# A change to a kernel

A Trainium2 kernel in raw Bass. Each change is traced through the code before it is run; then its result is given, and at the end why.

## The inputs

From the reference program:

~~~python
D_MODEL = 1024
BATCH = 1
SEQ = 1024
DEPTH = 1
DEC_BATCH = 8
DEC_SEQ = 4
PAST_LEN = 512
PAGE_SIZE = 128
N_META = 16
MIX_WIDTH = D_MODEL
POOL_WIDTH = MIX_WIDTH // 2
POOL_WINDOWS = (2, 4, 8, 16)
POOL_GROUP = POOL_WIDTH // len(POOL_WINDOWS)
POOL_HIST = max(POOL_WINDOWS) - 1
ATTN_WIDTH = MIX_WIDTH - POOL_WIDTH
HEAD_DIM = 64
N_HEADS = ATTN_WIDTH // HEAD_DIM
SB_BLOCK = 128
SB_BIAS_HI = -2.0
SB_BIAS_LO = -9.0
N_GROUPS = 4
EXPERTS_PER_GROUP = 8
N_EXPERTS = N_GROUPS * EXPERTS_PER_GROUP
TOP_K = 2
D_EXPERT = D_MODEL // 2
MOE_BLOCK = 64
EPS = 1e-6
kernel_name = 'hymba_pool_stickbreak_hmoe_step'
_drawn_inputs = setup_inputs
def setup_inputs(seed: int = 0) -> dict:
    key = jax.random.key(seed)
    ks = jax.random.split(key, 24)
    f32 = jnp.float32
    n_pages = PAST_LEN // PAGE_SIZE
    n_used = DEC_BATCH * n_pages
    n_phys = n_used + n_used // 4
    nrm = lambda k, shape, s: jax.random.normal(k, shape, f32) * s
    page_table = jax.random.permutation(ks[5], n_phys)[:n_used].reshape(DEC_BATCH, n_pages).astype(jnp.int32)
    sb_bias = jnp.broadcast_to(jnp.linspace(SB_BIAS_HI, SB_BIAS_LO, N_HEADS, dtype=f32), (DEPTH, N_HEADS)) + nrm(ks[20], (DEPTH, N_HEADS), 0.05)
    return {
        'x_prompt': nrm(ks[0], (BATCH, SEQ, D_MODEL), 1.0),
        'x_sample': nrm(ks[1], (DEC_BATCH, DEC_SEQ, D_MODEL), 1.0),
        'cache_k': nrm(ks[2], (DEPTH, n_phys, PAGE_SIZE, N_HEADS, HEAD_DIM), 1.0),
        'cache_v': nrm(ks[3], (DEPTH, n_phys, PAGE_SIZE, N_HEADS, HEAD_DIM), 1.0),
        'state_pool': nrm(ks[4], (DEPTH, DEC_BATCH, POOL_HIST, POOL_WIDTH), 1.0),
        'page_table': page_table,
        'meta_tokens': nrm(ks[6], (N_META, D_MODEL), 1.0),
        'norm_mix': 1.0 + nrm(ks[7], (DEPTH, D_MODEL), 0.02),
        'w_in': nrm(ks[8], (DEPTH, D_MODEL, POOL_WIDTH + 3 * ATTN_WIDTH), D_MODEL ** -0.5),
        'g_q': 1.0 + nrm(ks[9], (DEPTH, HEAD_DIM), 0.02),
        'g_k': 1.0 + nrm(ks[10], (DEPTH, HEAD_DIM), 0.02),
        'sb_bias': sb_bias,
        'w_pool': nrm(ks[11], (DEPTH, len(POOL_WINDOWS), POOL_GROUP, POOL_GROUP), POOL_GROUP ** -0.5),
        'pool_scale': 1.0 + nrm(ks[12], (DEPTH, POOL_WIDTH), 0.02),
        'w_out': nrm(ks[13], (DEPTH, MIX_WIDTH, D_MODEL), MIX_WIDTH ** -0.5),
        'norm_ffn': 1.0 + nrm(ks[14], (DEPTH, D_MODEL), 0.02),
        'w_group': nrm(ks[15], (DEPTH, D_MODEL, N_GROUPS), D_MODEL ** -0.5),
        'w_expert': nrm(ks[16], (DEPTH, D_MODEL, N_EXPERTS), D_MODEL ** -0.5),
        'w_gate': nrm(ks[17], (DEPTH, N_EXPERTS, D_MODEL, D_EXPERT), D_MODEL ** -0.5),
        'w_up': nrm(ks[18], (DEPTH, N_EXPERTS, D_MODEL, D_EXPERT), D_MODEL ** -0.5),
        'w_down': nrm(ks[19], (DEPTH, N_EXPERTS, D_EXPERT, D_MODEL), D_EXPERT ** -0.5),
    }
def setup_inputs(seed=0):
    import zlib
    import numpy as np
    out = dict(_drawn_inputs(seed))
    spreads = {}
    factors = {'g_q': 23.775, 'pool_scale': 2.938, 'norm_ffn': 3.341}
    for name, (base, spread) in spreads.items():
        noise = np.random.default_rng([zlib.crc32(name.encode()), seed]).standard_normal(out[name].shape)
        drawn = base * np.exp(spread * noise) if base else spread * noise
        out[name] = __import__('jax').numpy.asarray(drawn.astype(out[name].dtype))
    for name, factor in factors.items():
        out[name] = (out[name] * factor).astype(out[name].dtype)
    return out
~~~

## The kernel

This version passes the check below. Parts that the changes do not touch are left out, as marked.

~~~python
import math
import concourse.bass as bass
from concourse import mybir
F32 = mybir.dt.float32
F32R = mybir.dt.float32r
I32 = mybir.dt.int32
U32 = mybir.dt.uint32
ACT = mybir.ActivationFunctionType
ALU = mybir.AluOpType
AXX = mybir.AxisListType.X
P = 128
D = 1024
# ... lines 13 to 15 left out
DB, DS = 8, 4
TS = DB * DS
T = TP + TS
NT = -(-T // P)
ROWS = [min(P, T - P * t) for t in range(NT)]
LAST = NT - 1
TAILP = TP - P * LAST
H, HD = 8, 64
# ... lines 24 to 30 left out
NPG = PAST // PAGE
EPS = 1e-6
CG = 256
# ... lines 34 to 37 left out
PIECES = [(0, 512), (512, 512), (1024, T - 1024)]
UCOLS = -(-T // 3)
UPIECES = [(UCOLS * i, min(UCOLS, T - UCOLS * i)) for i in range(3)]
NE, NGRP, EPG = 32, 4, 8
F = D // 2
FT = F // P
CAP = 96
OVB = 2 * T // CAP
NBLK = NE + OVB
NOVC = OVB + 3
NCOL = NE + NOVC
OVMAX = -(-T // CAP) - 1
# ... lines 50 to 56 stand in the diff
class Chain:
    def __init__(self, eng, sem):
        self.eng, self.sem, self.n = eng, sem, 0
    def done(self, ins):
        self.n += 1
        ins.then_inc(self.sem, 1)
        return self.n
    def settle(self):
        self.eng.wait_ge(self.sem, self.n)
    def link(self, ins):
        self.done(ins)
        self.settle()
def hybrid_step(nc, x_prompt, x_sample, cache_k, cache_v, state_pool, page_table, meta_tokens,
# ... lines 70 to 84 left out
    PAIR = 64
    PAIRED = PAIR + ROWS[-1]
    HI_COLS, GAP, LO_COLS = slice(0, ROWS[-1]), slice(ROWS[-1], PAIR), slice(PAIR, PAIRED)
# ... lines 88 to 121 left out
    rs, at = place("rs", [P, 2], F32, at)
# ... lines 123 to 125 left out
    lo_sum, _ = place("lo_sum", [ROWS[-1], 2 * CG], F32, at_c)
# ... lines 127 to 160 left out
    NVS = 2
# ... lines 162 to 193 left out
    xmid, at_e = place("xmid", [P, NT, D], F32, at_q)
    w_part = 4 * KT * CG
    OCOLS = [(0, CG), (CG, 2 * CG), (3 * CG, CG)]
    NO = len(OCOLS)
    at_o = [at_m + 512, at_e, at_m + 512 + w_part]
    wo_raw = [place(f"wo_raw{n}", [P, KT, OCOLS[n][1]], F32, at_o[n])[0] for n in range(NO)]
# ... lines 200 to 202 left out
    for n in range(1, NO):
        for lst, nm in ((wo_hi, "wo_hi"), (wo_lo, "wo_lo")):
            tns, at = place(f"{nm}{n}", [P, KT, OCOLS[n][1]], F32R, at)
# ... lines 206 to 216 left out
    xg, xeT, yo = [], [], []
    at = at_e + size
    for i in range(2):
        tns, at = place(f"xg{i}", [P, D], F32, at)
        xg.append(tns)
# ... lines 222 to 242 left out
    gffn, at = place("gffn", [P, D], F32, at_u)
    nT = [place(f"nT{i}", [P, KT, P], F32, at_e + 4 * D * i)[0] for i in range(2)]
# ... lines 245 to 258 left out
    def slot_tables(q):
        lo, n = BATCHES[q][0], BATCHES[q][1] - BATCHES[q][0]
        if q < 2:
            return row_oh[:, :, 0:n, :], rhs[:, :, 0:n, :]
        at = lo - BATCHES[2][0]
        return late_oh[:, :, at:at + n, :], late_rhs[:, :, at:at + n, :]
    (before, ones, io_row, io4, io8, jt, tok, io_slot, gmx, goh, gex, gw, oh, mx, gt, rk, rsum, eb, bsum) = table(at_a, at_ss, (
        ("before", [P, P], F32), ("ones", [P, P], F32), ("io_row", [P, P], F32), ("io4", [P, NGRP], F32),
        ("io8", [P, EPG], F32), ("jt", [P, OVMAX], F32), ("tok", [P, NT], F32), ("io_slot", [P, CAP], F32), ("gmx", [P, NT], F32),
        ("goh", [P, NT, NGRP], F32), ("gex", [P, NT, NGRP], F32), ("gw", [P, NT], F32), ("oh", [P, 2, NT, EPG], F32),
        ("mx", [P, 2, NT], F32), ("gt", [P, 2, NT], F32), ("rk", [P, 2, NT], F32),
        ("rsum", [P, NT], F32), ("eb", [P, NT, NE], F32), ("bsum", [P, NT, NE], F32)))
# ... lines 271 to 304 left out
    TAIL = units.index((LAST, 0))
    def o_ps(t):
        return bank[:, 6 + tiles.index(t) % 2, :].rearrange("p (c n) -> p c n", n=P)
# ... lines 308 to 367 left out
    def smp_out(part, g, rows):
        lo = PAIR * part + TAILP + SQ * DS * g
# ... lines 370 to 375 left out
    def sem(name):
        return nc.alloc_semaphore(name)
# ... lines 378 to 386 left out
    s_xs = sem("x_normed")
# ... lines 388 to 391 left out
    s_lt = sem("last_tile_low_products_copied")
# ... lines 393 to 442 left out
    s_qz = sem("q_spread")
    s_wold = [sem(f"w_out_loaded{n}") for n in range(NO)]
    s_woh = sem("w_out_hi_ready")
    s_wol = sem("w_out_lo_ready")
    s_xr = [sem(f"residual_loaded{t}") for t in range(NT)]
    s_wo = sem("w_out_product")
    s_xm = sem("residual_added")
    s_wr = sem("router_weights_loaded")
    s_wg = sem("router_gain_applied")
    s_tbl = sem("router_tables_ready")
# ... lines 453 to 458 stand in the diff
    s_lgp = sem("logits_product")
    s_lg = sem("logits_ready")
    s_nst = [sem(f"rows_stored{i}") for i in range(2)]
    s_yst = sem("residual_stored")
    s_gx = sem("group_shifted")
    s_ge = sem("group_exp")
    s_eb = sem("experts_marked")
    s_rkp = sem("ranks_product")
    s_ohr = sem("slot_one_hots")
    s_tbp = sem("tables_product")
# ... lines 469 to 504 left out
    def v_steps(t):
        return [steps.index(("v", half, t)) for half in range(2)]
# ... lines 507 to 509 left out
    ends = [steps.index(("v", 0, LAST)) + 1] + [NT * n for n in range(2, 7)] + [NS + NUS // 2, NS + NUS]
    wsteps = [(0, t) for t in tiles] + [(n, t) for t in range(NT) for n in (1, 2)]
    obank = [0, 1, 2, 3, 4, 5, 0, 1, 2, 3] + [s % 3 for s in range(9, len(wsteps) - 1)]
# ... lines 513 to 516 left out
    def tile_done(t):
        return wsteps.index((NO - 1, t)) + 1
    def out_ps(s):
        return bank[:, obank[s], 0:OCOLS[wsteps[s][0]][1]]
# ... lines 521 to 524 left out
    def norm_ps(t):
        return bank[:, 4:6, :].rearrange("p b (c n) -> p (b c) n", n=P)
    def wide_ps(s):
        return bank[:, (4, 5, 2, 3)[s - NS] if s < NS + 4 else 4 + (s - NS) % 2, :]
    def pool_ps(g, piece):
        n = [n for n, pieces in enumerate(pool_slots) if (g, piece) in pieces][0]
        at = ROWS[-1] * pool_slots[n].index((g, piece))
        turn = tiles.index(units[pool_from + n - 2][0])
# ... lines 533 to 535 left out
    k_scr = nc.dram_tensor("k_scr", [DB, NPG, PAGE, AW], F32).ap()
    v_scr = nc.dram_tensor("v_scr", [DB, NPG, PAGE, AW], F32).ap()
# ... lines 538 to 574 left out
    assert not {parts.index((NE - 1, j)) % NWS for j in range(3)} & set(OVER[0])
    def slot_of(b, i, j):
        return parts.index((b, j)) % NWS if type(b) is int else OVER[i][j]
# ... lines 578 to 587 left out
    def loaded(b, i, j):
        turns = {len([c for c in range(3 * NE) if c % NWS == n]) for n in OVER[i]}
        assert type(b) is int or len(turns) == 1
        return 16 * (parts.index((b, j)) // NWS + 1) if type(b) is int else 8 * (b - i) + 16 * (max(turns) + 1 - NE // 2)
# ... lines 592 to 613 left out
    with nc.allow_non_contiguous_dma(reason="small vectors and broadcasts"), blk as block:
        @block.sync
        def _(sp):
# ... lines 617 to 637 left out
            def copy_page(n):
                src, dst = ((cache_k, k_scr), (cache_v, v_scr))[n // (DB * NPG)]
                b, j = n // NPG % DB, n % NPG
                page = sp.value_load(pt_sb[0:1, b * NPG + j:b * NPG + j + 1], min_val=0, max_val=cache_k.shape[0] - 1)
                sp.dma_start(dst[b, j].rearrange("(a p) d -> a p d", a=1),
                             src[bass.ds(page, 1), :, :, :].rearrange("a p h d -> a p (h d)")).then_inc(s_cp, 16)
            def load_v_up(t):
                if t >= NVS:
                    sp.wait_ge(s_dv, t - NVS + 1)
                dst, loaded = v_up[t % NVS], s_vup[t % NVS]
                if t == 0:
                    sp.dma_start(dst[1:16, :], v_all[0:15, :]).then_inc(loaded, 16)
                    sp.dma_start(dst[16:P, :], v_all[15:P - 1, :]).then_inc(loaded, 16)
                elif t < LAST:
                    sp.dma_start(dst[:, :], v_all[P * t - 1:P * t + P - 1, :]).then_inc(loaded, 16)
                else:
                    sp.dma_start(dst[0:TAILP, :], v_all[P * t - 1:TP - 1, :]).then_inc(loaded, 16)
# ... lines 655 to 743 left out
            def load_w_out(n):
                lo, cols = OCOLS[n]
                sp.dma_start(wo_raw[n][:, :, :], w_out_v[:, :, lo:lo + cols]).then_inc(s_wold[n], 16)
# ... lines 747 to 756 left out
            for t in tiles:
                lo = P * t - META
                if t == 0:
                    sp.dma_start(xmid[0:META, 0, :], meta_tokens).then_inc(s_xr[t], 16)
                    sp.dma_start(xmid[META:P, 0, :], x_prompt[0, 0:P - META, :]).then_inc(s_xr[t], 16)
                elif t < LAST:
                    sp.dma_start(xmid[:, t, :], x_prompt[0, lo:lo + P, :]).then_inc(s_xr[t], 32)
                else:
                    sp.dma_start(xmid[0:TAILP, t, :], x_prompt[0, lo:SEQ, :]).then_inc(s_xr[t], 16)
                    sp.dma_start(xmid[TAILP:TAILP + TS, t, :],
# ... lines 767 to 770 left out
            sp.wait_ge(s_wo, NT)
            sp.dma_start(gffn[:, :], norm_ffn.to_broadcast([P, D])).then_inc(s_wr, 16)
# ... lines 773 to 775 left out
            def load_half(j, e, b, i, half):
                part = (gate_v, up_v, down_v)[j][slice(e, e + 1) if type(e) is int else bass.ds(e, 1)].rearrange("a p k f -> (a p) k f")
                dst = weights_of(b, i, j)
                h = dst.shape[1] // 2
                k = slice(h * half, h * half + h)
                sp.dma_start(dst[:, k, :], part[:, k, :]).then_inc(s_wl[slot_of(b, i, j)][half], 16)
# ... lines 782 to 804 left out
            for t in range(NT):
                r = ROWS[t]
                if t == LAST:
                    sp.wait_ge(s_wo, len(wsteps))
                    load_part(6)
                if t == 7:
                    sp.wait_ge(s_wo, tile_done(t))
                    load_part(4)
                sp.wait_ge(s_n2, t + 1)
                sp.dma_start(n_scr[row0(t):row0(t) + r, :], xg[t % 2][0:r, :]).then_inc(s_nst[t % 2], 16)
                sp.dma_start(y_all[row0(t):row0(t) + r, :], xmid[0:r, t, :]).then_inc(s_yst, 16)
                if t == LAST:
                    load_part(7)
                if t in (1, 3, 5):
                    sp.wait_ge(s_wo, tile_done(t))
                    load_part({1: 0, 3: 1, 5: 3}[t])
                if t in (3, 7):
                    sp.wait_ge(s_yst, 16 * (t + 1))
                    sp.wait_ge(s_n2T, t + 1)
# ... lines 824 to 827 left out
            sp.wait_ge(s_lgp, NT)
# ... lines 829 to 851 left out
        def _(pool):
# ... lines 853 to 893 left out
            def diff(g):
# ... lines 895 to 900 left out
                while n < w:
                    dst, dsts = wsum[k % 2], wsmall[k % 2]
                    chain.done(pool.tensor_tensor(dst[:, 2 * n - 1:16 + TP], src[:, 2 * n - 1:16 + TP],
                                                  src[:, n - 1:16 + TP - n], ALU.add))
                    chain.done(pool.tensor_tensor(dsts[:, :, 2 * n - 1 + 1:20], srcs[:, :, 2 * n - 1 + 1:20],
                                                  srcs[:, :, n:20 - n], ALU.add))
                    chain.settle()
                    src, srcs, n, k = dst, dsts, 2 * n, k + 1
# ... lines 909 to 924 left out
            pool.wait_ge(s_wo, NT)
# ... lines 926 to 943 left out
            def gather(b):
# ... lines 945 to 948 left out
                pool.indirect_dma_start(out=xg[i][0:CAP, :], out_offset=None, in_=n_scr,
                                        in_offset=bass.IndirectOffsetOnAxis(ap=rows_named(b, gidx), axis=0),
                                        bounds_check=T - 1, oob_is_err=False).then_inc(s_gl[i], 16)
            def scatter(b):
                pool.wait_ge(s_ya, copies(b))
                pool.wait_ge(s_yd, copies(b))
                if b >= NE:
                    pool.wait_ge(s_sx2, b - NE + 1)
                pool.indirect_dma_start(out=y_all,
                                        out_offset=bass.IndirectOffsetOnAxis(ap=rows_named(b, sidx), axis=0),
                                        in_=yo[b % 2][:, :], in_offset=None, compute_op=ALU.add,
                                        bounds_check=T - 1, oob_is_err=False).then_inc(s_sc, 16)
            def moved(b):
# ... lines 962 to 967 stand in the diff
            for b in range(3):
                gather(b)
            e = expert_of[NE - 1]
            for part in range(2):
                chain.link(pool.tensor_scalar(lidx[:, part:part + 1], tab[:, e:e + 1], 2.0, float(part), ALU.mult, ALU.add))
            for b in range(NE - 1):
                if b + 3 < NE:
                    gather(b + 3)
                scatter(b)
                if b < NE - 2:
# ... lines 978 to 980 left out
            def scatter_half(part):
                pool.wait_ge(s_ya, NE + part)
                pool.wait_ge(s_yd, NE + part)
                pool.indirect_dma_start(out=y_all.rearrange("t (h d) -> (t h) d", h=2),
                                        out_offset=bass.IndirectOffsetOnAxis(ap=lidx[:, part:part + 1].bitcast(U32), axis=0),
                                        in_=yo[1][:, DH * part:DH * part + DH], in_offset=None, compute_op=ALU.add,
# ... lines 987 to 1001 left out
        def _(act):
# ... lines 1003 to 1012 left out
            def root(i):
                act.wait_ge(s_ssq, i + 1)
                if i >= 2:
                    act.wait_ge(s_xs, i - 1)
                act.activation(rs[0:ROWS[i], i % 2:i % 2 + 1], ss[0:ROWS[i], i % 2:i % 2 + 1],
                               ACT.Sqrt, bias=eps_col[0:ROWS[i], 0:1], scale=1.0 / D).then_inc(s_rms, 1)
            def hi_rows(t):
                r = ROWS[t]
                act.wait_ge(s_xT, t + 1)
                last = act.activation(xh[:, :, row0(t):row0(t) + r], rows_ps(t)[:, :, 0:r], ACT.Copy)
                if t == LAST:
                    last = act.activation(x_pair[:, :, HI_COLS], rows_ps(t)[:, :, 0:r], ACT.Copy)
# ... lines 1025 to 1034 left out
            def split_hi(n, k=slice(0, KT)):
# ... lines 1036 to 1038 left out
                act.activation(w_hi[n % 2][:, k, :], w_raw[n % 2][:, k, :], ACT.Copy).then_inc(s_whi, 1)
# ... lines 1040 to 1044 left out
            act.activation(w_hi[0][:, 0:KT // 2, :], w_raw[0][:, 0:KT // 2, :], ACT.Copy).then_inc(s_whi, 1)
# ... lines 1046 to 1050 left out
            for s in range(NS + 4):
# ... lines 1052 to 1056 left out
                if s < NV:
# ... lines 1058 to 1062 left out
                    if t < LAST:
                        act.activation(vv[0:r, t, half * CG:half * CG + CG], proj_ps(s)[0:r, :], ACT.Copy).then_inc(s_v, 1)
                    else:
                        act.activation(sq[half][0:r, :], proj_ps(s)[PAIR:PAIR + r, :], ACT.Copy).then_inc(s_lt, 1)
                if 0 <= m < NQK:
# ... lines 1068 to 1073 left out
                    if steps[s][2] == LAST:
                        act.activation(sq[m % 2][0:r, :], proj_ps(s)[PAIR:PAIR + r, :], ACT.Copy).then_inc(s_lt, 1)
# ... lines 1076 to 1085 left out
                if 4 <= m < NQK + 4:
# ... lines 1087 to 1089 left out
                    dst = qT if kind == "q" else kT
                    act.activation(dst[:, 2 * half:2 * half + 2, row0(t):row0(t) + r],
                                   head_ps(m - 4)[:, :, 0:r], ACT.Copy).then_inc(s_ke, 1)
            def keep_head(u, a):
# ... lines 1094 to 1101 left out
                if u == TAIL:
                    bias = bias_tail[:, a:a + 1]
                    act.activation(keep_of(u, a)[:, 0:2 * 512], z_ps(a), ACT.Sigmoid, bias=bias, scale=-HD ** -0.5)
                    last = act.activation(keep_of(u, a)[:, 2 * 512:TP], z_tail_ps(a), ACT.Sigmoid, bias=bias,
                                          scale=-HD ** -0.5)
                else:
                    h = 2 * units[u][1] + a
                    last = act.activation(keep_of(u, a), z_ps(a)[:, 0:w], ACT.Sigmoid, bias=bias_bc[:, h:h + 1],
                                          scale=-HD ** -0.5)
# ... lines 1111 to 1113 left out
            act.activation(es[:, :, :, 1:16],
                           bank[:, 6, 0:NG * DB * HIST].rearrange("p (g b i) -> p g b i", g=NG, b=DB),
                           ACT.Copy).then_inc(s_uc, 1)
            for i, (g, piece) in enumerate(usteps):
# ... lines 1118 to 1122 left out
                if piece < 2:
                    act.activation(u_ext[:, g, 16 + lo:16 + lo + n], ps[:, 0:n], ACT.Copy).then_inc(s_uc, 1)
                else:
                    act.activation(u_ext[:, g, 16 + lo:16 + TP], ps[:, 0:TP - lo], ACT.Copy).then_inc(s_uc, 1)
                    act.activation(es[:, g, :, 16:20], ps[:, TP - lo:T - lo].rearrange("p (b j) -> p b j", j=DS),
                                   ACT.Copy).then_inc(s_uc, 1)
                    act.activation(us_cols[:, g, :], ps[:, TP - lo:T - lo], ACT.Copy).then_inc(s_uc, 1)
# ... lines 1130 to 1133 left out
            act.activation(up_rows[:, :], bank[0:TAILP, 6, :], ACT.Copy).then_inc(s_ur, 1)
            act.activation(us_rows[:, :], bank[0:TS, 7, :], ACT.Copy).then_inc(s_ur, 1)
            def keep_new(g):
# ... lines 1137 to 1139 left out
                act.activation(smp_keep[:, PAST:NKS], z_new_ps, ACT.Sigmoid, bias=bias_smp[:, 0:1],
                               scale=-HD ** -0.5).then_inc(s_sgn, 1)
            def keep_past(g):
# ... lines 1143 to 1145 left out
                act.activation(smp_keep[:, 0:PAST], z_past_ps, ACT.Sigmoid, bias=bias_smp[:, 0:1],
                               scale=-HD ** -0.5).then_inc(s_sgp, 1)
            def copy_keys(k, j):
# ... lines 1149 to 1152 left out
                act.activation(kTs[k % 2][:, j, :], bank[:, 4 + n % 2, :], ACT.Copy).then_inc(s_te, 1)
            def copy_sample_weights(g):
                for j in range(2):
# ... lines 1156 to 1159 left out
                    if j == 0:
                        act.activation(smp_wT[:, 0:NPG, :], t_ps(n), ACT.Copy).then_inc(s_te, 1)
                    else:
                        act.activation(smp_wT[0:ROWS[-1], NPG, :], t_ps(n)[0:ROWS[-1], 0, :], ACT.Copy).then_inc(s_te, 1)
            def copy_sample_o(g):
# ... lines 1165 to 1167 left out
                act.activation(o_sb[:, :], o_smp_ps, ACT.Copy).then_inc(s_os, 1)
            def hi_sample(g):
                n = ring_at["smp", g]
                act.wait_ge(s_t, turned("smp", g))
                for half in range(2):
                    rows = slice(64 * half, 64 * half + 64)
                    last = act.activation(smp_out(HI, g, rows), smp_in(n, half, rows), ACT.Copy)
                last.then_inc(s_osh, 1)
            def pooling_hi(n):
                act.wait_ge(s_cst2, 16 * NCONST)
                act.wait_ge(s_pm, pool_count(n))
                for g, piece in pool_slots[n]:
                    src = pool_ps(g, piece)
                    if piece < 2:
                        last = act.activation(cat[:, 4 * piece:4 * piece + 4, HI, g, :], src.rearrange("p (t n) -> p t n", n=P),
                                              ACT.Copy, scale=pscale[:, g:g + 1])
                    else:
                        last = act.activation(cat_tail[:, g, HI_COLS], src[:, 0:ROWS[-1]], ACT.Copy, scale=pscale[:, g:g + 1])
                last.then_inc(s_ph, 1)
            def copy_sums(u, js=range(9)):
                for j, group in enumerate(groups(u)):
# ... lines 1189 to 1200 left out
                    dst = qT_sum[u % 2][0:keys, a, c:c + many, :]
                    if len(group) == 2:
                        src = src.rearrange("p (a c) n -> p a c n", a=2)
                        dst = qT_sum[u % 2][0:keys, :, c:c + many, :]
                    act.activation(dst, src, ACT.Identity, bias=one_col[0:keys, 0:1], scale=-1.0).then_inc(s_te, 1)
            def hi_o(t):
# ... lines 1207 to 1209 left out
                act.activation(cat_tile(HI, t)[:, HP:KT, 0:r], o_ps(t)[:, :, 0:r], ACT.Copy).then_inc(s_oh, 1)
            def split_out_hi(n):
# ... lines 1212 to 1217 left out
                act.activation(wo_hi[n][:, :, :], wo_raw[n][:, :, :], ACT.Copy).then_inc(s_woh, 1)
            for i in range(NU + 3):
# ... lines 1220 to 1241 left out
                if i == 1:
                    copy_sums(0, range(2, 9))
                elif 1 < i <= NU:
                    copy_sums(i - 1)
                if 2 <= i < NU + 2 and i - 2 == last_unit(units[i - 2][0]):
                    hi_o(units[i - 2][0])
                if pool_slot(i) is not None:
                    pooling_hi(pool_slot(i))
                for g in range(NSG):
                    if i == smp_turn(g) + SUMMED_2:
# ... lines 1252 to 1265 stand in the diff
                lo, hi = BATCHES[q]
                act.wait_ge(s_gx, 2 * q + 1)
                act.activation(gex[:, lo:hi, :], gex[:, lo:hi, :], ACT.Exp).then_inc(s_ge, 1)
                act.wait_ge(s_gx, 2 * q + 2)
                act.activation(gt[:, 1, lo:hi], gt[:, 1, lo:hi], ACT.Exp).then_inc(s_ge, 1)
            def copy_turned(i):
                r = ROWS[i]
                act.wait_ge(s_n2T, i + 1)
                if i >= 2:
                    act.wait_ge(s_lgp, i - 1)
                act.activation(nT[i % 2][:, :, 0:r], norm_ps(i)[:, :, 0:r], ACT.Copy).then_inc(s_n2c, 1)
            def square_mid(t):
                r, c = ROWS[t], slice(t % 2, t % 2 + 1)
                act.wait_ge(s_xm, tile_done(t))
                if t >= 1:
                    act.wait_ge(s_ssq2, t)
                act.activation(junk2[0:r, :], xmid[0:r, t, :], ACT.Square, accum_out=ss[0:r, c]).then_inc(s_ssq2, 1)
            def root_mid(t):
                r, c = ROWS[t], slice(t % 2, t % 2 + 1)
                act.wait_ge(s_ssq2, t + 1)
                act.activation(rs[0:r, c], ss[0:r, c], ACT.Sqrt, bias=eps_col[0:r, 0:1],
                               scale=1.0 / D).then_inc(s_rms2, 1)
            for t in range(LAST):
                if t >= 1:
                    copy_turned(t - 1)
                square_mid(t)
                root_mid(t)
                if t == 5:
# ... lines 1294 to 1308 stand in the diff
                act.activation(xeT[i][:, 0:KT // 2, :], xT_ps[:, 0:KT // 2, 0:CAP], ACT.Copy).then_inc(s_xe, 1)
            def silu(b, i):
                act.wait_ge(s_gp, 8 * b + 8)
                since(act, s_h, b)
                act.activation(sgl[:, :, :], pair_ps(i)[:, :, up_first(b, i), :], ACT.Silu).then_inc(s_si, 1)
            def left_rows(b, i):
                act.wait_ge(s_dp, 8 * b + 8)
                if type(b) is not int:
                    act.wait_ge(s_gc, b - NE + 1)
                gates = gates_of(b, i)
                since(act, s_sc, 16 * b - 16 if type(b) is int else 16 * b)
                act.activation(yo[i][:, 0:512], y_left_ps, ACT.Copy, scale=gates)
                for g in range(2):
                    last = act.activation(yo[i][rows_of(g), DA:D], y_right_ps(g), ACT.Copy, scale=gates[rows_of(g), :])
                last.then_inc(s_ya, 1)
            def last_wide_rows(b):
                act.wait_ge(s_sc, 16 * b - 16)
                for part in range(2):
                    act.wait_ge(s_dp, 8 * b + 4 * part + 4)
                    act.activation(yo[1][:, DH * part:DH * part + DQ], last_wide_ps(part), ACT.Copy,
                                   scale=gates_of(b, 1)).then_inc(s_ya, 1)
# ... lines 1330 to 1352 left out
        def _(dve):
            chain = Chain(dve, s_dve)
            def norm_rows(i):
                r, c = ROWS[i], slice(i % 2, i % 2 + 1)
                dve.wait_ge(s_rms, i + 1)
                chain.link(dve.reciprocal(rs[0:r, c], rs[0:r, c]))
                dve.scalar_tensor_tensor(out=xt[i % 3][0:r, :], in0=xt[i % 3][0:r, :], scalar=rs[0:r, c],
                                         in1=gmix[0:r, :], op0=ALU.mult, op1=ALU.mult).then_inc(s_xs, 1)
# ... lines 1361 to 1380 left out
            def norm_heads(m):
# ... lines 1382 to 1385 left out
                chain.link(dve.reciprocal(hr[0:r, m % 2, :], hr[0:r, m % 2, :]))
# ... lines 1387 to 1403 left out
            for s in range(NS + 1):
# ... lines 1405 to 1410 left out
                if s < NS and steps[s][2] == LAST:
                    kind, half, r = steps[s][0], steps[s][1], ROWS[LAST]
                    if kind == "v":
                        dve.wait_ge(s_lt, half + 1)
                        dve.tensor_tensor(vv[0:r, LAST, half * CG:half * CG + CG], proj_ps(s)[0:r, :], sq[half][0:r, :],
                                          ALU.add).then_inc(s_v, 1)
                    else:
                        dve.wait_ge(s_lt, 2 + (m + 1) // NT)
                        dve.tensor_tensor(proj_ps(s)[0:r, :], proj_ps(s)[0:r, :], sq[m % 2][0:r, :], ALU.add).then_inc(s_ls, 1)
                if 0 <= m < NQK:
# ... lines 1421 to 1424 left out
                    dve.tensor_scalar(hs[0:r, m % 2, :], hs[0:r, m % 2, :], 1.0 / HD, EPS,
                                      ALU.mult, ALU.add).then_inc(s_hms, 1)
# ... lines 1427 to 1441 left out
            for g in range(NSG):
                chain.link(dve.tensor_scalar(pflt[:, 3:4], pflt[:, 1:2], float(DS), float(TAILP + DS * SQ * g), ALU.mult, ALU.add))
                chain.link(dve.tensor_tensor(pflt[:, 4:5], pflt[:, 3:4], pflt[:, 0:1], ALU.add))
# ... lines 1445 to 1447 left out
                chain.link(dve.tensor_scalar(smp_mask[:, g, :], smp_mask[:, g, :], -1.0, 1.0, ALU.mult, ALU.add))
            chain.link(dve.memset(bias_smp[:, :], 0.0))
            for h in range(H):
                chain.link(dve.tensor_scalar(pflt[:, 5:6], pflt[:, 2:3], float(h), None, ALU.is_equal))
                chain.link(dve.scalar_tensor_tensor(out=bias_smp[:, :], in0=pflt[:, 5:6], scalar=bias_bc[:, h:h + 1],
                                                    in1=bias_smp[:, :], op0=ALU.mult, op1=ALU.add))
# ... lines 1454 to 1456 left out
            dve.reciprocal(rcnt[:, :], rcnt[:, :]).then_inc(s_mask, 1)
            dve.wait_ge(s_mask, 2)
            def pool_lo(n):
                dve.wait_ge(s_ph, n + 1)
                for g, piece in pool_slots[n]:
# ... lines 1462 to 1465 left out
                    else:
                        src = src[:, 0:ROWS[-1]]
                        hi, lo = [cat_tail[:, g, cols] for cols in (HI_COLS, LO_COLS)]
# ... lines 1469 to 1520 left out
            def lo_o(t):
                r = P if t < LAST else TAILP
                dve.wait_ge(s_oh, tiles.index(t) + 1)
# ... lines 1524 to 1574 left out
            def mark(q):
                lo, hi = BATCHES[q]
                ts, n = slice(lo, hi), hi - lo
                if q == 0:
                    dve.wait_ge(s_tbl, 1)
                dve.wait_ge(s_lg, hi)
                group = goh[:, ts, :]
                first_best(group, gmx[:, ts], rsum[:, ts], lg[:, ts, 0:NGRP], io4, n, NGRP)
                dve.tensor_tensor(gex[:, ts, :], lg[:, ts, 0:NGRP], wide(gmx[:, ts], NGRP), ALU.subtract).then_inc(s_gx, 1)
                chain.link(dve.tensor_tensor(tmp32[:, 0:n, :].rearrange("p t (g e) -> p t g e", g=NGRP),
                                             lg[:, ts, NGRP:NGRP + NE].rearrange("p t (g e) -> p t g e", g=NGRP),
                                             by_group(group), ALU.mult))
                chain.link(dve.reduce_sum(le[:, 0:n, :], tmp32[:, 0:n, :].rearrange("p t (g e) -> p t e g", g=NGRP), axis=AXX))
                first_best(oh[:, 0, ts, :], mx[:, 0, ts], rsum[:, ts], le[:, 0:n, :], io8, n, EPG)
                chain.link(dve.scalar_tensor_tensor(out=le[:, 0:n, :], in0=oh[:, 0, ts, :], scalar=-3.0e38, in1=le[:, 0:n, :],
                                                    op0=ALU.mult, op1=ALU.add))
                first_best(oh[:, 1, ts, :], mx[:, 1, ts], rsum[:, ts], le[:, 0:n, :], io8, n, EPG)
                dve.tensor_tensor(gt[:, 1, ts], mx[:, 1, ts], mx[:, 0, ts], ALU.subtract).then_inc(s_gx, 1)
                for k in range(2):
                    chain.done(dve.tensor_tensor(ek[:, k, 0:n, :].rearrange("p t (g e) -> p t g e", g=NGRP),
                                                 by_expert(oh[:, k, ts, :]), by_group(group), ALU.mult))
                chain.settle()
                last = dve.tensor_tensor(eb[:, ts, :], ek[:, 0, 0:n, :], ek[:, 1, 0:n, :], ALU.add)
                for t in range(lo, min(hi, LAST)):
                    chain.link(last)
                    if t == 0:
                        last = dve.tensor_copy(bsum[:, 1, :], eb[:, 0, :])
                    else:
                        last = dve.tensor_tensor(bsum[:, t + 1, :], bsum[:, t, :], eb[:, t, :], ALU.add)
                last.then_inc(s_eb, 1)
            def place_slots(q):
                lo, hi = BATCHES[q]
                ts, n = slice(lo, hi), hi - lo
                dve.wait_ge(s_ge, 2 * q + 2)
                chain.link(dve.reduce_sum(gw[:, ts], gex[:, ts, :], axis=AXX))
                chain.link(dve.reciprocal(gw[:, ts], gw[:, ts]))
                chain.link(dve.tensor_scalar(gt[:, 0, ts], gt[:, 1, ts], 1.0, None, ALU.add))
                chain.link(dve.reciprocal(gt[:, 0, ts], gt[:, 0, ts]))
                chain.link(dve.tensor_tensor(gt[:, 0, ts], gt[:, 0, ts], gw[:, ts], ALU.mult))
                chain.link(dve.tensor_tensor(gt[:, 1, ts], gt[:, 1, ts], gt[:, 0, ts], ALU.mult))
                def each(ap, m):
                    return ap.rearrange("p k (t x) -> p k t x", x=1).to_broadcast([P, 2, n, m])
                dve.wait_ge(s_rkp, q + 1)
                if q == 1:
                    dve.wait_ge(s_tbp, 1)
                one_hot, named = slot_tables(q)
                ranks = rank_ps[:, 0:NE * n].rearrange("p (x t e) -> p x t e", x=1, e=NE).to_broadcast([P, 2, n, NE])
                chain.link(dve.tensor_tensor(prod[:, :, 0:n, :], ek[:, :, 0:n, :], ranks, ALU.mult))
                chain.link(dve.reduce_sum(rk[:, :, ts], prod[:, :, 0:n, :], axis=AXX))
                rows = tok[:, ts].rearrange("p (x t y) -> p x t y", x=1, y=1).to_broadcast([P, 2, n, NE])
                chain.done(dve.tensor_tensor(named[:, :, :, 0:NE], ek[:, :, 0:n, :], rows, ALU.mult))
                slots = io_slot[:, :].rearrange("p (x y s) -> p x y s", x=1, y=1).to_broadcast([P, 2, n, CAP])
                chain.done(dve.tensor_tensor(one_hot, slots, each(rk[:, :, ts], CAP), ALU.is_equal))
                chain.settle()
                dve.tensor_tensor(named[:, :, :, NE:2 * NE], ek[:, :, 0:n, :], each(gt[:, :, ts], NE), ALU.mult).then_inc(s_ohr, 1)
# ... lines 1630 to 1647 stand in the diff
                dve.tensor_scalar(lg[0:r, t, :], logit_ps(t)[0:r, :], rs[0:r, t % 2:t % 2 + 1], None, ALU.mult).then_inc(s_lg, 1)
            for s, (n, t) in enumerate(wsteps):
                if s in (2, 7):
# ... lines 1651 to 1657 stand in the diff
                    dve.wait_ge(s_xr[t], 32)
# ... lines 1659 to 1668 stand in the diff
                    if t in (3, 6):
                        mark(t // 3 - 1)
# ... lines 1671 to 1678 stand in the diff
            dve.wait_ge(s_rkp, len(BATCHES) + 1)
            chain.link(dve.tensor_tensor(cmp_[:, :, :], wide(count_ps, OVMAX), over(jt[:, :], NE), ALU.is_gt))
            chain.link(dve.reduce_sum(nov[:, :], cmp_[:, :, :], axis=AXX))
            chain.link(dve.tensor_tensor_scan(ovend[:, :], nov[:, :], nov[:, :], 0.0, ALU.add, ALU.bypass))
            chain.link(dve.tensor_tensor(ovst[:, :], ovend[:, :], nov[:, :], ALU.subtract))
            chain.link(dve.tensor_copy(ovm[0:1, OVB:OVB + 1], ovend[0:1, NE - 1:NE]))
            ends_ = ovend[0:1, :].rearrange("p (x e) -> p x e", x=1).to_broadcast([1, OVB, NE])
            blocks_ = io_row[0:1, 0:OVB].rearrange("p (o x) -> p o x", x=1).to_broadcast([1, OVB, NE])
            chain.link(dve.tensor_tensor(past[:, :, :], ends_, blocks_, ALU.is_le))
            chain.link(dve.reduce_sum(ovm[0:1, 0:OVB], past[:, :, :], axis=AXX))
            chain.link(dve.tensor_scalar(ovm[0:1, 0:OVB], ovm[0:1, 0:OVB], float(NE - 1), None, ALU.min))
# ... lines 1690 to 1752 left out
            def resume_dve():
# ... lines 1754 to 1764 left out
                chain.link(dve.scalar_tensor_tensor(out=all_(rw[:, :, :]), in0=bk[:, :], scalar=-float(CAP), in1=all_(rk[:, :, :]),
                                                    op0=ALU.mult, op1=ALU.add))
                chain.link(dve.tensor_tensor(ov[:, :], ov[:, :], bk[:, :], ALU.add))
                chain.link(dve.tensor_scalar(bk[:, :], bk[:, :], 0.0, None, ALU.is_gt))
                chain.link(dve.tensor_tensor(ov[:, :], ov[:, :], bk[:, :], ALU.mult))
                chain.link(dve.tensor_scalar(ov[:, :], ov[:, :], -1.0, None, ALU.add))
# ... lines 1771 to 1779 left out
                chain.done(dve.tensor_scalar(tab[:, NE:NCOL], ov_ps[:, 0:NOVC], float(T), None, ALU.add))
# ... lines 1781 to 1794 left out
        def _(pe):
            def transpose_x(t):
                r = ROWS[t]
                pe.wait_ge(s_xs, t + 1)
# ... lines 1799 to 1826 left out
            def project(s, ks=range(KT)):
                kind, half, t = steps[s]
                r, n = ROWS[t], order.index((kind, half))
# ... lines 1830 to 1866 left out
            def project_u(i):
                g, piece = usteps[i]
                s, n = NS + i, 6 + g // 2
                lo, cols = UPIECES[piece]
# ... lines 1871 to 1878 left out
                for k in range(KT):
                    for j, (a, b) in enumerate(((w_hi, xh), (w_hi, xl), (w_lo, xh))):
                        last = pe.matmul(wide_ps(s)[:, 0:cols], a[n % 2][:, k, c:c + P], b[:, k, lo:lo + cols],
# ... lines 1882 to 1889 left out
            def pooling_products(n):
                pe.wait_ge(s_cst2, 16 * NCONST)
                turn = tiles.index(units[pool_from + n - 2][0])
# ... lines 1893 to 1895 left out
                for g, piece in pool_slots[n]:
                    lo, cols = PIECES[piece]
                    pe.wait_ge(s_d, g + 1)
                    d = u_ext[:, g, 16 + lo:16 + lo + cols] if piece < 2 else d_tail[:, g, :]
                    pe.matmul(pool_ps(g, piece)[:, 0:cols], wp_sb[:, g, :], d, start=True, stop=True).then_inc(s_pm, 1)
            def scores(u):
# ... lines 1902 to 1917 left out
                else:
                    pe.wait_ge(s_ur, 2)
                    for a, lo, n in ((0, 1024, TAILP), (1, 1024, TAILP), (0, 0, 512), (0, 512, 512), (1, 0, 512), (1, 512, 512)):
                        for j in range(4):
                            h = 4 * a + j
                            rows, cols = slice(64 * (h % 2), 64 * (h % 2) + 64), slice(32 * j, 32 * j + 32)
                            z = z_tail_ps(a) if lo == 1024 else z_ps(a)[:, lo:lo + n]
                            last = pe.matmul(z[cols, :], qT[rows, h // 2, row0(LAST):row0(LAST) + TAIL_Q],
# ... lines 1926 to 2001 left out
            def sum_values(u, part):
# ... lines 2003 to 2006 left out
                if part == 0:
                    pe.wait_ge(s_te, copied("sum", u, len(groups(u)) - 1))
                    pe.wait_ge(s_dv, min(t + 1, NT))
                    turn = tiles.index(t)
# ... lines 2011 to 2035 left out
            def out_product(s, ks=range(KT)):
                n, t = wsteps[s]
# ... lines 2038 to 2042 left out
                if n == 0:
                    pe.wait_ge(s_ol, tiles.index(t) + 1)
                if ks[0] == 0 and s == [m for m, _ in wsteps].index(n):
                    pe.wait_ge(s_woh, n + 1)
                    pe.wait_ge(s_wol, n + 1)
                if ks[0] == 0 and bank_free(s):
                    pe.wait_ge(s_xm, bank_free(s))
                for k in ks:
                    if t == LAST:
                        for b in (wo_hi, wo_lo):
                            last = pe.matmul(out_ps(s)[0:PAIRED, :], cat_tail[:, k, :], b[n][:, k, :],
                                             start=(k == 0 and b is wo_hi), stop=(k == KT - 1 and b is wo_lo))
                        continue
                    for j, (a, b) in enumerate(((HI, wo_hi), (HI, wo_lo), (LO, wo_hi))):
                        last = pe.matmul(out_ps(s)[0:r, :], cat_tile(a, t)[:, k, 0:r], b[n][:, k, :],
                                         start=(k == 0 and j == 0), stop=(k == KT - 1 and j == 2))
                if KT - 1 in ks:
                    last.then_inc(s_wo, 1)
# ... lines 2061 to 2122 left out
            def logits(t):
                r = ROWS[t]
                pe.wait_ge(s_n2c, t + 1)
# ... lines 2126 to 2129 left out
                for k in range(KT):
                    last = pe.matmul(logit_ps(t)[0:r, :], nT[t % 2][:, k, 0:r], w_r[:, k, :],
                                     start=(k == 0), stop=(k == KT - 1))
                last.then_inc(s_lgp, 1)
            def transpose_mid(t):
                r = ROWS[t]
                pe.wait_ge(s_xm, tile_done(t))
                if t >= 1:
                    pe.wait_ge(s_n2c, t)
                for k in range(KT):
                    last = pe.transpose(norm_ps(t)[:, k, 0:r], xmid[0:r, t, k * P:(k + 1) * P], ident[0:r, 0:r])
                last.then_inc(s_n2T, 1)
            def ranks(q):
                lo, hi = BATCHES[q]
                pe.wait_ge(s_eb, q + 1)
                if q == 0:
                    pe.wait_ge(s_tbl, 1)
                    pe.wait_ge(s_xm, max(s for s in range(len(wsteps)) if obank[s] == 3) + 1)
                if q >= 1:
                    pe.wait_ge(s_ohr, q)
                for t in range(lo, hi):
                    r, out = ROWS[t], rank_ps[:, NE * (t - lo):NE * (t - lo + 1)]
                    last = pe.matmul(out, before[0:r, :], eb[0:r, t, :], start=True, stop=(t == 0))
                    if t > 0:
                        last = pe.matmul(out, ones[:, :], bsum[:, t, :], start=False, stop=True)
                last.then_inc(s_rkp, 1)
# ... lines 2156 to 2158 left out
            def tables(q):
                lo, hi = BATCHES[q]
                pe.wait_ge(s_ohr, q + 1)
                one_hot, named = slot_tables(q)
                for t in range(lo, hi):
                    for k in range(2):
                        r = ROWS[t]
                        last = pe.matmul(tab_ps, one_hot[0:r, k, t - lo, :], named[0:r, k, t - lo, :],
                                         start=(t == 0 and k == 0), stop=(t == LAST and k == 1))
                last.then_inc(s_tbp, 1)
            for s in range(2, len(wsteps) - 2):
                out_product(s)
                n, t = wsteps[s]
                if n == 1 and t >= 1:
                    transpose_mid(t - 1)
                if n == NO - 1 and t >= 1:
                    logits(t - 1)
                    if t == 5:
                        ranks(0)
                    if t == 6:
                        tables(0)
                    if t == 7:
                        ranks(1)
            def keep_warm(n):
                for _ in range(n):
                    pe.matmul(bank[:, 4, 0:P], ident[:, :], ident[:, :], start=True, stop=True)
            s = len(wsteps) - 2
            out_product(s, range(0, 1))
            transpose_mid(LAST - 1)
            out_product(s, range(1, 3))
# ... lines 2189 to 2203 stand in the diff
                pe.wait_ge(s_gl[i], gathered)
                if not (type(b) is int and b == 0):
                    pe.wait_ge(s_xe, b)
                    pe.wait_ge(s_xc, b)
                for k in range(KT):
                    last = pe.transpose(xT_ps[:, k, 0:CAP], xg[i][0:CAP, k * P:(k + 1) * P], ident[0:CAP, 0:CAP])
                last.then_inc(s_xt, 1)
            def turns(b, i):
                return 16 * (b // 2 + 1) if type(b) is int else 8 * (b - i) + 16
            def gate_up_product(b, i, half):
                if half == 0:
# ... lines 2215 to 2324 left out
~~~

## The check

Each version is built for the chip and then run in the instruction-level simulator with its race detector on. The run must end, and the outputs must be finite and agree with the reference within bounds. A version can fail by a data race, a semaphore race, a deadlock, NaN or inf, wrong values, a read of memory that it has not written, or a refusal by the build. The simulator fills memory that was never written with NaN and refuses most reads of bytes that still belong to an earlier tile.

## Change 1, to the kernel above

~~~diff
--- before.py
+++ after.py
@@ -50,7 +50,7 @@
 NCONST = 3
 SPREAD_ROWS = 16
 START_WARM = 16
-BATCHES = [(0, 3), (3, 6), (6, LAST), (LAST, NT)]
+BATCHES = [(0, 3), (3, 6), (6, NT)]
 NB = max(hi - lo for lo, hi in BATCHES)
 def row0(t):
     return P * t
@@ -453,6 +453,8 @@
     s_zr = sem("last_logits_cleared")
     s_ssq2 = sem("sumsq2_ready")
     s_rms2 = sem("rms2_ready")
+    s_lrn = sem("last_rows_norm_ready")
+    s_lrs = sem("last_rows_scaled")
     s_n2 = sem("ffn_normed")
     s_n2T = sem("ffn_transposed")
     s_n2c = sem("ffn_copied")
@@ -962,6 +964,10 @@
                 if b < NE - 3 or b >= NE:
                     pool.wait_ge(s_gl[(b + 3) % 2], 16 * ((b + 3) // 2 + 1))
                 pool.wait_ge(s_sc, scatters(b))
+            r = ROWS[LAST]
+            pool.wait_ge(s_lrs, 1)
+            pool.tensor_tensor(xg[0][0:r, :].rearrange("r (k p) -> r k p", p=P), xg[0][0:r, :].rearrange("r (k p) -> r k p", p=P),
+                               gffn[0:r, :].rearrange("r (p k) -> r k p", p=P), ALU.mult).then_inc(s_n2, 1)
             for i in range(2):
                 pool.wait_ge(s_nst[i], 16 * len(range(i, NT, 2)))
             pool.wait_ge(s_yst, 16 * NT)
@@ -1252,14 +1258,6 @@
                         copy_sample_o(g)
                 if i == smp_turn(NSG - 1) + 2:
                     split_out_hi(0)
-            def low_products(n):
-                r, cols = ROWS[LAST], OCOLS[n][1]
-                s = wsteps.index((n, LAST))
-                act.wait_ge(s_wo, s + 1)
-                if n >= 1:
-                    act.wait_ge(s_xm, wsteps.index((n - 1, LAST)) + 1)
-                act.activation(lo_sum[:, 0:cols], out_ps(s)[PAIR:PAIR + r, :], ACT.Copy).then_inc(s_lt, 1)
-            low_products(0)
             for n in range(1, NO):
                 split_out_hi(n)
             def exps(q):
@@ -1294,15 +1292,19 @@
                     exps(0)
                 if t == 7:
                     exps(1)
+            def scale_last_rows():
+                r = ROWS[LAST]
+                act.wait_ge(s_lrn, 1)
+                act.wait_ge(s_nst[0], 16 * (LAST // 2))
+                act.activation(xg[0][0:r, :].rearrange("r (k p) -> r p k", p=P),
+                               xmid[0:r, LAST, :].rearrange("r (p k) -> r p k", p=P), ACT.Copy,
+                               scale=rs[0:r, 0:1]).then_inc(s_lrs, 1)
             copy_turned(LAST - 1)
-            low_products(1)
-            exps(2)
-            low_products(2)
             act.activation(hr[:, 0, 0:1], one_col[:, :], ACT.Sqrt)
             square_mid(LAST)
-            copy_turned(LAST)
             root_mid(LAST)
-            exps(3)
+            scale_last_rows()
+            exps(2)
             def block_left(b, i):
                 act.wait_ge(s_xt, b + 1)
                 since(act, s_gp, 8 * b - 8)
@@ -1630,18 +1632,25 @@
             def norm_scale(t):
                 r = ROWS[t]
                 c = slice(t % 2, t % 2 + 1)
-                if t == LAST:
-                    place_slots(2)
                 if t == 0:
                     dve.wait_ge(s_wr, 64)
                     dve.wait_ge(s_zr, 1)
                 dve.wait_ge(s_rms2, t + 1)
+                if t == LAST:
+                    dve.reciprocal(rs[0:r, c], rs[0:r, c]).then_inc(s_lrn, 1)
+                    dve.wait_ge(s_lrn, 1)
+                    return
                 chain.link(dve.reciprocal(rs[0:r, c], rs[0:r, c]))
                 if t >= 2:
                     dve.wait_ge(s_nst[t % 2], 16 * (t // 2))
                 rows = [a.rearrange("r (p k) -> r p k", p=P) for a in (xmid[0:r, t, :], gffn[0:r, :])]
                 dve.scalar_tensor_tensor(out=xg[t % 2][0:r, :].rearrange("r (k p) -> r p k", p=P), in0=rows[0],
                                          scalar=rs[0:r, c], in1=rows[1], op0=ALU.mult, op1=ALU.mult).then_inc(s_n2, 1)
+            def turn_copied():
+                r = ROWS[LAST]
+                dve.wait_ge(s_n2T, NT)
+                dve.wait_ge(s_lgp, LAST - 1)
+                dve.tensor_copy(nT[LAST % 2][:, :, 0:r], norm_ps(LAST)[:, :, 0:r]).then_inc(s_n2c, 1)
             def scale_logits(t):
                 r = ROWS[t]
                 dve.wait_ge(s_lgp, t + 1)
@@ -1651,7 +1660,6 @@
                     split_out_lo({2: 1, 7: 2}[s])
                 if (n, t) == (1, LAST):
                     scale_logits(LAST - 1)
-                    mark(2)
                 r = ROWS[t]
                 lo, cols = OCOLS[n]
                 if n == 0:
@@ -1659,10 +1667,11 @@
                 dve.wait_ge(s_wo, s + 1)
                 dst = xmid[0:r, t, lo:lo + cols]
                 if t == LAST:
-                    dve.wait_ge(s_lt, 6 + n + 1)
-                    chain.link(dve.tensor_tensor(dst, dst, lo_sum[:, 0:cols], ALU.add))
+                    chain.link(dve.tensor_tensor(dst, out_ps(s)[PAIR:PAIR + r, :], dst, ALU.add))
                 dve.tensor_tensor(dst, out_ps(s)[0:r, :], dst, ALU.add).then_inc(s_xm, 1)
                 if n == NO - 1:
+                    if t == LAST:
+                        turn_copied()
                     norm_scale(t)
                     if 1 <= t < LAST:
                         scale_logits(t - 1)
@@ -1671,8 +1680,8 @@
                     if t in (5, 7):
                         place_slots((t - 5) // 2)
             scale_logits(LAST)
-            mark(3)
-            place_slots(3)
+            mark(2)
+            place_slots(2)
             dve.wait_ge(s_tbp, len(BATCHES))
             dve.tensor_scalar(tab[:, 0:NE], tab_ps[:, 0:NE], float(T), None, ALU.add).then_inc(s_ix, 1)
             chain.link(dve.tensor_copy(gtab[:, 0:NE], tab_ps[:, NE:2 * NE]))
@@ -2189,15 +2198,13 @@
             logits(LAST - 1)
             out_product(s, range(3, KT))
             out_product(s + 1)
-            ranks(2)
+            tables(1)
             transpose_mid(LAST)
             logits(LAST)
-            tables(1)
+            keep_warm(18)
+            ranks(2)
+            keep_warm(8)
             tables(2)
-            keep_warm(8)
-            ranks(3)
-            keep_warm(5)
-            tables(3)
             counts()
             keep_warm(10)
             def transpose_block(b, i, gathered):
~~~

### Trace

**Step 1, the hunks in order.**
- `BATCHES` goes from four entries to three. This alters `NB`, `slot_tables`, and the counts of `s_gx`, `s_ge`, `s_eb`, `s_rkp`, `s_ohr` and `s_tbp`.
- New semaphores `s_lrn` and `s_lrs`.
- GpSimd gains a `tensor_tensor` over `xg[0]` and `gffn`, which raises `s_n2`.
- ScalarE loses `low_products` (`lo_sum`, `s_lt`) and `copy_turned(LAST)`, gains `scale_last_rows`, and `exps(2)` moves to the end.
- VectorE: `norm_scale(LAST)` only takes a reciprocal; `turn_copied` is new; the last tile's low half is added from PSUM; `mark(2)` and `place_slots(2)` move behind `scale_logits(LAST)`.
- TensorE: `tables(1)` moves up, `ranks(2)` moves down, and the `keep_warm` counts change.

**Step 2, sizes.** TP = 1040, T = 1072, NT = 9, LAST = 8, `ROWS[8]` = 48, TAILP = 16, PAIRED = 112. `wsteps` has 27 entries: (2,7) is 24, (1,8) is 25, (2,8) is 26. The batches are (0,3), (3,6), (6,9), and NB stays 3. `slot_tables(2)` gives `at` = 0, n = 3. The old batches reached late positions 0:2 and 2:3, so the same three positions are covered.

**Step 3, does the last tile's sum stay legal and right?** `chain.link(dve.tensor_tensor(dst, out_ps(s)[PAIR:PAIR + r, :], dst, ALU.add))` has one PSUM input starting at partition 64 and one SBUF input starting at 0. The Trainium skill's VectorE page lets the compiler compare start partitions of SBUF inputs only, and its hang needs two SBUF tensor inputs. The PSUM page allows one PSUM input. The next add takes rows 0:48 and waits through `link`. The sum (x + low) + high is unchanged. The bank is released by `s_xm` after both reads. Sound.

**Step 4, does any wait still need `s_lt` above 6?** The removed increments took it from 6 to 9. The only printed wait above 6, `6 + n + 1`, is removed too. `split_out_hi(1)` loses an `s_wo` wait in front of it; its own waits are in left-out lines 1212 to 1217, so that point stays open.

**Step 5, `nT[0]` and `s_n2c`.** ScalarE raises `s_n2c` for tiles 0 to 7 and VectorE adds the ninth. Could the ninth arrive early? `turn_copied` waits `s_n2T` at 9. `transpose_mid(8)` in turn waits `s_n2c` at 8, so all ScalarE increments come first. The previous reader of `nT[0]` is `logits(6)`, and `dve.wait_ge(s_lgp, LAST - 1)` is 7, which covers it. `logits(8)` waits for 9, so `keep_warm(18)`, which writes bank 4, comes after the VectorE read of banks 4 and 5. Closed.

**Step 6, `rs` and the reciprocal.** `root_mid(8)` writes `rs[0:48, 0]`. `scale_logits(6)` read column 0 in VectorE's step 24, and `square_mid(8)` waits `s_xm` at 27, from step 26, so that read is past. The reciprocal raises `s_lrn`; VectorE waits on it before `scale_logits(8)`, ScalarE before using `rs[0:r, 0:1]` as scale. Both then only read.

**Step 7, `xg[0]` and the layout.** ScalarE writes position k·128+p with `xmid[p·8+k]`·rs. It waits `s_nst[0]` at 64, which is the stores of tiles 0, 2, 4, 6. GpSimd waits `s_lrs`, reads the same position and multiplies by `gffn[p·8+k]`: shapes 48×8×128 on all three operands, in place with one pattern, all in SBUF. The product order equals the old (x·rs)·g. Who writes `gffn` for GpSimd? The load raises `s_wr`; VectorE waited `s_wr` at 64 at tile 0, and `s_lrn` then `s_lrs` carry that order on. Right values, ordered.

**Step 8, `s_n2`.** Eight VectorE increments precede the reciprocal on a FIFO engine; GpSimd's ninth hangs on `s_lrs`. The sync wait for 9 then stores `xg[0]` and `xmid`, after ScalarE's read of `xmid` and GpSimd's read of `gffn`. The gathers into `xg` wait `s_nst[0]` at 80 and `s_nst[1]` at 64. No wait can be met by the wrong engine.

**Step 9, deadlock walk.** TensorE after step 26 meets `tables(1)`, wanting `s_ohr` = 2. `place_slots(1)` runs at the end of VectorE's step 24. It needs `s_rkp` 2 (`ranks(1)`, issued at t = 7), `s_ge` 4 (`exps(1)` after `mark(1)` at t = 6) and `s_tbp` 1 (`tables(0)`). All precede. `transpose_mid(8)` wants `s_xm` 27; steps 25 and 26 need `logits(7)` and out products already issued. VectorE then waits `s_n2T` 9 and `s_rms2` 9, which ScalarE gives after `copy_turned(7)`. `scale_last_rows` needs only `s_lrn` and old stores. Then `logits(8)`, `mark(2)`, `exps(2)` (`s_gx` 5 and 6), `ranks(2)` (`s_eb` 3), `place_slots(2)` (`s_ge` 6, `s_rkp` 3), `tables(2)` (`s_ohr` 3). No cycle.

**Step 10, can early `tables(1)` hit a bank being read?** VectorE may then be in `scale_logits(7)` or reading `out_ps(25)`. The address of `tab_ps` is not shown. In the passing order `tables(0)` opens the sum with `start`, and `logits(6)`, `ranks(1)`, `logits(7)`, `ranks(2)`, `logits(8)` and out products on banks 0 to 2 run before `tables(1)` adds. By the PSUM page a `start` in that bank would have cleared its bits and lost the sum, so `tab_ps` shares no bank and quadrant with those. The move meets no reader.

**Step 11, batch of three.** `mark(2)` writes `bsum[7]` and `bsum[8]` (range 6 to 8); `ranks(2)` reads `bsum` 6, 7, 8, with 6 from `mark(1)`. The reads of `ek` in `place_slots(1)` are finished before `mark(2)`: VectorE has by then waited on its own later increment, `s_lrn`. Rows 48:128 of tile 8's logits are the cleared ones (`s_zr`). `rank_ps` takes 96 columns, as for batches 0 and 1; `ranks(2)` waits `s_ohr` at 2, after the last read. The final waits use `len(BATCHES)`.

**Step 12, the sqrt preload.** `act.activation(hr[:, 0, 0:1], ...)` now runs before `s_wo` 27 is known. Where `hr` lies is left out, so an alias cannot be tested.

**Step 13, weighing.** No printed line yields a fault. The riskiest access is the three-engine path through `xg[0]`, closed by `act.wait_ge(s_nst[0], 16 * (LAST // 2))` and `pool.wait_ge(s_lrs, 1)`. What remains is hidden aliasing of `hr` or of `split_out_hi(1)`, which would be a data race. The forecast is a pass.

Verdict before the run: it passes the check (chance of passing: 86 in 100).

### Result

The version passed the check.

## Why change 1 passed

A near version read memory that it had not written, or went out of bounds:

~~~text
RuntimeError: Attempt to read data for sbuf tensor xg0_136 (id: 93) accessed memory that's potentially conflicting with
  - wo_lo0_130 (line 81, 
~~~

From that version to this one:

~~~diff
--- before.py
+++ after.py
@@ -454,6 +454,6 @@
     s_ssq2 = sem("sumsq2_ready")
     s_rms2 = sem("rms2_ready")
-    s_rn = sem("last_rows_norm_ready")
-    s_xs = sem("last_rows_scaled")
+    s_lrn = sem("last_rows_norm_ready")
+    s_lrs = sem("last_rows_scaled")
     s_n2 = sem("ffn_normed")
     s_n2T = sem("ffn_transposed")
@@ -966,5 +966,5 @@
                 pool.wait_ge(s_sc, scatters(b))
             r = ROWS[LAST]
-            pool.wait_ge(s_xs, 1)
+            pool.wait_ge(s_lrs, 1)
             pool.tensor_tensor(xg[0][0:r, :].rearrange("r (k p) -> r k p", p=P), xg[0][0:r, :].rearrange("r (k p) -> r k p", p=P),
                                gffn[0:r, :].rearrange("r (p k) -> r k p", p=P), ALU.mult).then_inc(s_n2, 1)
@@ -1295,9 +1295,9 @@
             def scale_last_rows():
                 r = ROWS[LAST]
-                act.wait_ge(s_rn, 1)
+                act.wait_ge(s_lrn, 1)
                 act.wait_ge(s_nst[0], 16 * (LAST // 2))
                 act.activation(xg[0][0:r, :].rearrange("r (k p) -> r p k", p=P),
                                xmid[0:r, LAST, :].rearrange("r (p k) -> r p k", p=P), ACT.Copy,
-                               scale=rs[0:r, 0:1]).then_inc(s_xs, 1)
+                               scale=rs[0:r, 0:1]).then_inc(s_lrs, 1)
             copy_turned(LAST - 1)
             act.activation(hr[:, 0, 0:1], one_col[:, :], ACT.Sqrt)
@@ -1638,6 +1638,6 @@
                 dve.wait_ge(s_rms2, t + 1)
                 if t == LAST:
-                    dve.reciprocal(rs[0:r, c], rs[0:r, c]).then_inc(s_rn, 1)
-                    dve.wait_ge(s_rn, 1)
+                    dve.reciprocal(rs[0:r, c], rs[0:r, c]).then_inc(s_lrn, 1)
+                    dve.wait_ge(s_lrn, 1)
                     return
                 chain.link(dve.reciprocal(rs[0:r, c], rs[0:r, c]))
~~~

The riskiest access is GpSimd's in-place `pool.tensor_tensor` on `xg[0]`. It may run only after `scale_last_rows` has written those rows, and `pool.wait_ge(s_lrs, 1)` keeps that order. In the printed code one instruction alone raises `s_lrs`: ScalarE's activation, which itself waits for `s_lrn` and for `s_nst[0]` at 64.

The near version shows what the fresh name protects. It wrote `s_xs = sem("last_rows_scaled")`, yet `s_xs = sem("x_normed")` already stood above. The engine functions are defined later and look the name up when they run, so `norm_rows` raised the new semaphore too, once for each of nine tiles at the start. GpSimd's wait for 1 was then already met by that old work. Its multiply could read `xg[0]` while the bytes still belonged to the w_out low parts, which fits the message's read of `xg0` in conflict with `wo_lo0`. The message does not print the reading instruction; the GpSimd multiply is the likely one.

The deciding rule comes from the code: a count orders a reader only if no earlier increment can reach it. Whether `s_rn` also collided is not shown.

The trace in hindsight. The forecast was right. One claim is false: step 1 says that the new `BATCHES` alters `NB`, but the largest batch was 3 before and is 3 after, as step 2 has it; the forecast does not rest on it. Steps 7 and 8 decided it, following `s_lrn` to `s_lrs` to `s_n2`; step 13 named `pool.wait_ge(s_lrs, 1)`, the wait that the near version broke. Step 8's "No wait can be met by the wrong engine" holds, though the trace never compared the new names with semaphores already defined, such as `s_xs`. Step 4's doubt over `split_out_hi(1)` and step 12's over `hr` rested on left-out lines; the run shows no fault there in the simulator and settles nothing about the chip. Step 10 reached `tab_ps` by inference from the passing order, since its address is not printed.

To carry over. When a change adds a semaphore in one long function with nested engine bodies, check that its name is not already bound there, and list every increment of it before trusting a wait for a small count.
